# A change to a kernel

A Trainium2 kernel in raw Bass. Each change is traced through the code before it is run; then its result is given, and at the end why.

## The inputs

From the reference program:

~~~python
D_MODEL = 1024
BATCH = 1
SEQ = 256
DEPTH = 1
HG_HEADS = 8
HG_KEY_DIM = 128
HG_VAL_DIM = D_MODEL // HG_HEADS
HG_KEY = HG_HEADS * HG_KEY_DIM
HG_VAL = HG_HEADS * HG_VAL_DIM
HG_CHUNK = 64
SG_GROUPS = 8
SG_GROUP_DIM = 64
SG_WIDTH = SG_GROUPS * SG_GROUP_DIM
SG_CHUNK = 128
FFN_HIDDEN = ((8 * D_MODEL // 3 + 255) // 256) * 256
PLE_DIM = 256
EPS = 1e-6
IN_SPLITS = (HG_KEY, HG_KEY, HG_KEY, HG_VAL, HG_VAL, SG_WIDTH, SG_WIDTH, D_MODEL, D_MODEL)
N_IN = HG_KEY * 3 + HG_VAL * 2 + SG_WIDTH * 2 + D_MODEL * 2
DEPTH_2 = 2
N_MIXERS = 2
FOURIER_GROUPS = 4
FOURIER_GROUP_DIM = D_MODEL // FOURIER_GROUPS
RET_HEADS = 4
RET_QK_DIM = D_MODEL // RET_HEADS
RET_V_DIM = 2 * RET_QK_DIM
RET_CHUNK = 128
ROPE_BASE = 10000.0
D_FF = -(-8 * D_MODEL // (3 * 256)) * 256
_drawn_inputs = setup_inputs
def setup_inputs(seed=0):
    out = dict(first_inputs(seed))
    for name, value in second_inputs(seed + 1).items():
        if name != "x":
            out[name + "_2"] = value
    return out
def setup_inputs(seed=0):
    import zlib
    import numpy as np
    out = dict(_drawn_inputs(seed))
    spreads = {}
    factors = {'sg_b': 2.684,
     'sg_ln_b': 5.742,
     'b_ada_2': 6.359,
     'norm_mix_g_2': 8.0,
     'norm_ffn_g_2': 8.0,
     'final_norm_g_2': 2.824,
     'b_ada_final_2': 4.281}
    for name, (base, spread) in spreads.items():
        noise = np.random.default_rng([zlib.crc32(name.encode()), seed]).standard_normal(out[name].shape)
        drawn = base * np.exp(spread * noise) if base else spread * noise
        out[name] = __import__('jax').numpy.asarray(drawn.astype(out[name].dtype))
    for name, factor in factors.items():
        out[name] = (out[name] * factor).astype(out[name].dtype)
    return out
~~~

## The kernel

This version passes the check below. Parts that the changes do not touch are left out, as marked.

~~~python
from contextlib import ExitStack
import concourse.bass as bass
from concourse import mybir
F32 = mybir.dt.float32
F32R = mybir.dt.float32r
U8 = mybir.dt.uint8
ALU = mybir.AluOpType
ACT = mybir.ActivationFunctionType
AX = mybir.AxisListType
P = 128
S = 256
TT = S // P
# ... lines 13 to 17 left out
HEADS = 8
HH = HEADS // 2
# ... lines 20 to 28 left out
STAGES = [("zu", 2), ("zv", 2), ("qa", 2), ("fa", 2), ("ba", 2), ("zi", 4), ("zg", 4),
          ("qb", 2), ("fb", 2), ("bb", 2), ("ga", 4), ("gb", 4), ("wb", 2), ("wa", 4),
# ... lines 31 to 40 left out
BANKS = 4
# ... lines 42 to 72 left out
def plan_psum():
    use, u = {}, 0
    for name, n in [("zu", 1), ("zv", 1), ("qa", 1), ("fa", 1), ("ba", 1), ("zi", 2), ("zg", 2),
                    ("qb", 1), ("fb", 1), ("bb", 1), ("ga", 2), ("gb", 2), ("wb", 2), ("wa", 2),
# ... lines 77 to 82 left out
    table = [("norm0", 4, "split"), ("rstd", 1, "rows_read"), ("sgu", 2, "sgu_read"), ("pa", 16, "p_copied"),
             ("offa", 2, "off_copied"), ("pva", 2, "pv_read"), ("tb", 2, "split"), ("pb", 16, "p_copied"),
# ... lines 85 to 90 left out
             ("norm4", 4, "norm"), ("sc", 4, "sc_read"), ("rows2", 2, "row_copied"),
# ... lines 92 to 108 left out
USE, JOB, RELEASE, SPLIT = plan_psum()
def tile_job(name, t, half=0):
# ... lines 111 to 126 left out
def program(nc, stream, x, pT, cols, rows, sg_wT, masks, ident, dft, rot, decay, out):
    with ExitStack() as ctx:
        base = (nc.sbuf_base + 255) // 256 * 256
        def sb(name, kb, shape, dt=F32):
            return nc.alloc_sbuf_tensor_at(name, shape, dt, offset=int(base + kb * 1024))
# ... lines 132 to 139 left out
        ones_r = sb("ones", 172.53125, [P, P], F32R)
        ones = ones_r[:].bitcast(F32)
# ... lines 142 to 154 left out
        ga = sb("ga", 156, [P, TT, D])
        gb = sb("gb", 193.25, [P, TT, D])
        vv = sb("vv", 164, [P, TT, D])
        zg = sb("zg", 185.25, [P, TT, D])
        hgrow = sb("hgrow", 201.25, [P, 2, 512])
        msk = sb("msk", 205.25, [P, 8, P], U8)
        sgw = sb("sgw", 185.25, [P, HEADS, P])
        vg = sb("vg", 189.25, [P, TT, 512])
        lnrow = sb("lnrow", 193.25, [P, 2, 512])
        qf = sb("qf", 112, [P, HH, S])
        qb = sb("qb", 116, [P, HH, S])
        kf = sb("kf", 120, [P, HH, S])
        kb = sb("kb", 124, [P, HH, S])
        tf = sb("tf", 128, [P, HH, S])
# ... lines 169 to 174 stand in the diff
        mskf = sb("mskf", 88, [P, 8, P])
        osq = sb("osq", 88, [P, TT, 512])
        on = sb("on", 92, [P, TT, 512])
        prow = sb("prow", 185.25, [P, 2, D])
        praw = sb("praw", 193.25, [P, 2, S])
        pt = [sb("pt_hi", 195.25, [P, 2, S], F32R), sb("pt_lo", 197.25, [P, 2, S], F32R)]
        dg = [sb("dg_hi", 88, [P, KT, P], F32R), sb("dg_lo", 92, [P, KT, P], F32R)]
        dgb = [sb("dgb_hi", 185.25, [P, KT, P], F32R), sb("dgb_lo", 189.25, [P, KT, P], F32R)]
        modr = sb("modr", 174.3125, [P, 2, KT], F32R)
        prod = sb("prod", 92, [P, 2, TT, 256])
        csr = sb("csr", 112, [P, 2, 768])
        cs = [sb("cs_hi", 185.25, [P, 2, 768], F32R), sb("cs_lo", 191.25, [P, 2, 768], F32R)]
        grow = [sb("grow0", 201.25, [P, D]), sb("grow1", 197.25, [P, D])]
        tt = [sb("tt_hi", 112, [P, TT, 4, 2 * HALF], F32R), sb("tt_lo", 134, [P, TT, 4, 2 * HALF], F32R)]
# ... lines 189 to 204 left out
        tp = [ctx.enter_context(nc.psum_tensor(f"tp{i}", [P, 512], F32)) for i in range(BANKS)]
        warm = tp[BANKS - 1]
        sems = {}
        def sem(name):
            if name not in sems:
                sems[name] = ctx.enter_context(nc.semaphore(name))
            return sems[name]
# ... lines 212 to 223 left out
        evac = [sem("evac0"), sem("evac1")]
        tp_done = sem("tp_done")
# ... lines 226 to 241 left out
        x_again = [sem("x_again0"), sem("x_again1")]
        prow_in = sem("prow_in")
        p_in = sem("p_in")
        dft_in = sem("dft_in")
        rot_in = sem("rot_in")
        decay_in = sem("decay_in")
        out_done = sem("out_done")
        out_ready = sem("out_ready")
        fin_done = sem("fin_done")
        last_half = sem("last_half")
        consts = sem("consts")
        zg_done = sem("zg_done")
        step = sem("step")
        a_step = sem("a_step")
        lb_e = sem("lb_e")
# ... lines 257 to 262 stand in the diff
        hg_tot = sem("hg_tot")
        pv_sq = sem("pv_sq")
        a_out = sem("a_out")
        b_out = sem("b_out")
        merged = sem("merged")
        silu_done = sem("silu_done")
        pt_hi = sem("pt_hi")
        pt_done = sem("pt_done")
        sig_done = sem("sig_done")
        cs_hi = sem("cs_hi")
        cs_done = sem("cs_done")
        dg_done = sem("dg_done")
        rot_done = sem("rot_done")
        mix_done = sem("mix_done")
        mix_hi = sem("mix_hi")
# ... lines 278 to 291 left out
        def wait_evac(eng, use):
            eng.wait_ge(evac[use % 2], use // 2 + 1)
# ... lines 294 to 316 left out
        def _(pool):
# ... lines 318 to 337 left out
            pool.wait_ge(tp_done, JOB["ta"] + 4)
            pool.dma_start(prow[:].rearrange("p a b -> p (a b)"),
                           rows[2:4, :].rearrange("(o a) b -> o (a b)", o=1).to_broadcast([P, 2 * D])).then_inc(prow_in, 16)
            for t in range(TT):
                pool.wait_ge(tp_done, JOB["tm"] + 2 * t + 2)
# ... lines 343 to 351 left out
            pool.wait_ge(tp_done, JOB["rows1"] + 2)
# ... lines 353 to 359 left out
        def _(pe):
# ... lines 361 to 368 left out
            def claim(k):
                if k >= BANKS:
                    name, value = RELEASE[k - BANKS]
                    pe.wait_ge(sem(name), value)
# ... lines 373 to 467 left out
            def outer_by_pieces(w, n, use, src, before, after):
# ... lines 469 to 507 left out
                for c in range(n - 4, n):
                    part(c, 1, 768, D, tp[BANKS - 1][:, 0:256], n - 4).then_inc(w_used, 1)
            def tiles(a):
                return lambda part, k, t: a[part][:, k, t * P:(t + 1) * P]
            def turn(k, srcs):
                claim(k)
                for n, a in enumerate(srcs):
                    mm = pe.transpose(tp[k % BANKS][:, n * P:(n + 1) * P], a, idn[:, 0:P])
                mm.then_inc(tp_done, 1)
# ... lines 517 to 532 left out
            def gate_rows(name, n_done, dg=dg):
                pe.wait_ge(dg_done, n_done)
                for half in range(2):
                    k = JOB[name] + half
                    claim(k)
                    for part in range(2):
                        mm = pe.matmul(tp[k % BANKS][:], ones_r[:],
                                       dg[part][:, 4 * half:4 * half + 4, :].rearrange("p a b -> p (a b)"),
                                       start=(part == 0), stop=(part == 1))
                    mm.then_inc(tp_done, 1)
# ... lines 543 to 559 left out
                    outer_by_pieces(W0[name], GROUPS, USE[name], tiles(gt), before, after)
            def embed():
                pe.wait_ge(pt_done, 1)
                w = W0["ple"]
                wait_chunk(w)
                for n in range(4):
                    t, half = n // 2, n % 2
                    claim(JOB["ple"] + n)
                    for k in range(2):
                        for m, (a, b) in enumerate([(1, 0), (0, 0), (0, 1)]):
                            mm = pe.matmul(tp[(JOB["ple"] + n) % BANKS][:], pt[a][:, k, t * P:(t + 1) * P],
                                           wsp[b][:, w % WS, k * D + half * 512:k * D + half * 512 + 512],
                                           start=(k == 0 and m == 0), stop=(k == 1 and m == 2))
                    mm.then_inc(tp_done, 1)
                claim_pair(USE["ffn0"])
# ... lines 575 to 585 stand in the diff
                        for hd in range(HH):
                            mm = pe.matmul(tp[k % BANKS][:, hd * P:(hd + 1) * P], sk[:, hd, s * P:(s + 1) * P],
                                           sq[:, hd, s * P:(s + 1) * P], start=True, stop=True)
                        mm.then_inc(tp_done, 1)
            def across(half):
                pe.wait_ge(hg_qupd, 8 * half + 8)
                pe.wait_ge(hg_kupd, 7 * half + 7)
                job = JOB["offa" if half == 0 else "offb"]
                for s in range(2):
                    k = job + s
                    claim(k)
                    ks, qs = (kf, qf) if s == 0 else (kb, qb)
                    for hd in range(HH):
                        mm = pe.matmul(tp[k % BANKS][:, hd * P:(hd + 1) * P], ks[:, hd, s * P:(s + 1) * P],
                                       qs[:, hd, (1 - s) * P:(2 - s) * P], start=True, stop=True)
                    mm.then_inc(tp_done, 1)
            def values(half):
                pe.wait_ge(sem("p_copied"), 16 * half + 16)
                pe.wait_ge(sem("off_copied"), 2 * half + 2)
                for t in range(TT):
                    k = JOB["pva" if half == 0 else "pvb"] + t
                    claim(k)
                    for hd in range(HH):
                        for s in range(2):
                            mm = pe.matmul(tp[k % BANKS][:, hd * P:(hd + 1) * P], at[:, s, hd, t * P:(t + 1) * P],
                                           vv[:, s, (HH * half + hd) * P:(HH * half + hd + 1) * P],
                                           start=(s == 0), stop=(s == 1))
                    mm.then_inc(tp_done, 1)
# ... lines 614 to 707 left out
            for name in ("qa", "fa", "ba"):
                for c in range(2):
                    if name == "qa" and c == 0:
                        claim_pair(USE["qa"])
                        first_feat(W0["qa"], USE["qa"])
                    else:
                        feat(W0[name] + c, USE[name], c)
                    if name == "ba" and c == 0:
                        pe.wait_ge(ln_done, 2)
                        pe.wait_ge(sgu_in, 48)
                        for t in range(TT):
                            k = JOB["sgu"] + t
                            claim(k)
                            for gr in range(8):
                                mm = pe.matmul(tp[k % BANKS][:, gr * 64:(gr + 1) * 64], sgw[:, gr, :],
                                               vg[:, t, gr * 64:(gr + 1) * 64], start=True, stop=True)
                            mm.then_inc(tp_done, 1)
            levels(0, "zi")
            for n, name in enumerate(("qb", "fb", "bb")):
                for c in range(2):
# ... lines 728 to 730 left out
                    if n == 1 and c == 1:
                        pe.wait_ge(b_out, 2)
# ... lines 733 to 759 left out
            def features(name, t, normed):
                for gr in range(4):
# ... lines 762 to 764 left out
                    claim(k)
                    for d in range(2):
                        for n, (a, b) in enumerate(passes(ht, cs)):
                            mm = pe.matmul(tp[k % BANKS][:, 0:2 * HALF].rearrange("p (a b) -> p a b", a=2),
# ... lines 769 to 771 left out
                    mm.then_inc(tp_done, 1)
# ... lines 773 to 804 left out
            for c in range(4):
# ... lines 806 to 808 left out
                if c:
                    for hd in ((), (0,), (1, 2), (3,))[c]:
                        k = JOB["sc"] + hd
                        claim(k)
                        for s in range(2):
                            for d in range(2):
                                mm = pe.matmul(tp[k % BANKS][:, s * S:(s + 1) * S], kr[:, hd, d, s * P:(s + 1) * P],
                                               qr[:, hd, d, :], start=(d == 0), stop=(d == 1))
                        mm.then_inc(tp_done, 1)
# ... lines 818 to 822 left out
            for c in range(8):
# ... lines 824 to 828 left out
                if c < RH:
                    for t in range(TT):
                        k = JOB["av"] + 2 * c + t
                        claim(k)
                        for s in range(2):
                            for n, (a, b) in enumerate([(ar_lo, vr_hi[:, s, c * RV:(c + 1) * RV]),
                                                        (ar_hi, vr_hi[:, s, c * RV:(c + 1) * RV]), (ar_hi, vr_lo[c][:, s, :])]):
                                mm = pe.matmul(tp[k % BANKS][:], a[:, c, s, t * P:(t + 1) * P], b,
                                               start=(s == 0 and n == 0), stop=(s == 1 and n == 2))
                        mm.then_inc(tp_done, 1)
# ... lines 839 to 848 left out
        def _(act):
            sc = nc.scalar
            act.dma_start(idn[:], ident).then_inc(idn_in, 16)
            act.dma_start(col[:], cols).then_inc(col_in, 16)
            def split_hi(w):
# ... lines 854 to 859 left out
                sc.activation(w_hi[:, w % WS, :], raw[:, n % RAW, :], ACT.Copy).then_inc(hi_done, 1)
# ... lines 861 to 864 left out
            def evacuate(dst, use, func, scale=1.0, last=True):
                ins = sc.activation(dst, pair[use % 2][:], func, scale=scale)
                if last:
                    ins.then_inc(evac[use % 2], 1)
            def hi(k, dst, src=None):
                if src is None:
                    at_least(act, tp_done, k + 1)
                    src = tp[k % BANKS][:]
                sc.activation(dst, src, ACT.Copy).then_inc(t_hi, 1)
            def norm_squares(q, t, n_x):
                act.wait_ge(x_ready, n_x) if n_x else act.wait_ge(x_in[t], 16)
                sc.activation(xn[:, t, :], xres[:, t, :], ACT.Square, accum_out=st[:, q, 0, 0:1]).then_inc(ss_done, 1)
            def norm_scaled(name, t, scale, shift, dst, half=1):
                k = tile_job(name, t, half)
                act.wait_ge(tp_done, k + 1)
                if k in SPLIT:
                    at_least(act, lo_done, SPLIT[k] - 1)
                for m in range(4):
                    f = 4 * half + m
                    ins = sc.activation(dst[:, m * P:(m + 1) * P], tp[k % BANKS][:, m * P:(m + 1) * P], ACT.Identity,
# ... lines 885 to 897 left out
                norm_hi(name, t, 1)
            def post_squares(q, t, w, use, halves):
                if t == 0:
                    act.wait_ge(half_ready, halves)
                else:
                    pair_ready(w)
                sc.activation(xn[:, t, :].rearrange("p (a b) -> p a b", a=2), pair[(use + t) % 2][:], ACT.Square,
                              accum_out=st[:, q, 0, 0:1]).then_inc(ss_done, 1)
            def turned(k, dst, q, t):
                hi(k, dst[0][:, 4 * q:4 * q + 4, t * P:(t + 1) * P], _four(tp[k % BANKS][:], k))
            def turned_tile(name, dst, t):
                for q in range(2):
                    turned(JOB[name] + 2 * t + q, dst, q, t)
            def _four(a, k):
                act.wait_ge(tp_done, k + 1)
# ... lines 913 to 928 stand in the diff
                sc.activation(v[5][:, :, 1, :], v[3][:, :, 1, :], ACT.Copy).then_inc(hg_staged, 1)
            def across(half):
                for s in range(2):
                    k = JOB["offa" if half == 0 else "offb"] + s
                    act.wait_ge(tp_done, k + 1)
                    if half:
                        act.wait_ge(tp_done, JOB["pva"] + 2)
                    sc.activation(at[:, s, :, (1 - s) * P:(2 - s) * P], tp[k % BANKS][:].rearrange("p (a b) -> p a b", a=HH),
                                  ACT.Copy).then_inc(sem("off_copied"), 1)
            def value_squares(half):
                for t in range(TT):
                    k = JOB["pva" if half == 0 else "pvb"] + t
                    act.wait_ge(tp_done, k + 1)
                    if half:
                        act.wait_ge(a_out, 2)
                    sc.activation(osq[:, t, :], tp[k % BANKS][:], ACT.Square).then_inc(pv_sq, 1)
            def hidden_his(jobs, j):
                k = JOB[jobs] + j
                hi(k, gt[0][:, 2 * j:2 * j + 2, :], _two(tp[k % BANKS][:], k))
            def ffn(name, jobs):
                w, use = W0[name], USE[name]
                for j in range(GROUPS):
                    pair_ready(w + 2 * j + 1)
                    if j >= 2:
                        act.wait_ge(tp_done, JOB[jobs] + j - 1)
                    sc.activation(prod[:, j % 2, :, :], pair[(use + j) % 2][:, :, 0:256], ACT.Silu).then_inc(silu_done, 1)
# ... lines 955 to 958 left out
            def _two(a, k):
                act.wait_ge(tp_done, k + 1)
                return a.rearrange("p (a b) -> p a b", a=2)
            def gate_rows(name, row):
                for half in range(2):
                    k = JOB[name] + half
                    act.wait_ge(tp_done, k + 1)
                    sc.activation(row[:, half * 512:(half + 1) * 512], tp[k % BANKS][:], ACT.Copy).then_inc(sem("row_copied"), 1)
            def hi_piece(w, q):
                act.wait_ge((first_in, next_in)[w][q], 16)
                sc.activation(w_hi[:, w, q * 512:(q + 1) * 512], raw[:, w, q * 512:(q + 1) * 512],
                              ACT.Copy).then_inc(hi_done, 1)
            def scaled_hi(t, half):
                k = tile_job("norm0", t, half)
                act.wait_ge(tp_done, k + 1)
                for m in range(4):
                    f = 4 * half + m
                    ins = sc.activation(hx[0][:, f, t * P:(t + 1) * P], tp[k % BANKS][:, m * P:(m + 1) * P], ACT.Identity,
# ... lines 977 to 980 left out
            def scaled_gelu(dst, use):
                act.wait_ge(rstd_done, RQ["norm0"] + 2)
                for t in range(TT):
                    ins = sc.activation(dst[:, t, :], pair[use % 2][:, t, :], ACT.Gelu, scale=st[:, RQ["norm0"] + t, 2, 0:1])
                ins.then_inc(evac[use % 2], 1)
# ... lines 986 to 1002 left out
            sc.activation(lbt[:, 1, :], lbt[:, 0, :], ACT.Exp).then_inc(lb_e, 1)
            act.wait_ge(sem("rows_read"), 1)
            sc.activation(ht[0][:], xg[:], ACT.Copy).then_inc(hn_hi, 1)
# ... lines 1006 to 1009 left out
            pair_ready(3)
            scaled_gelu(vg, USE["zv"])
            tick(3)
            def head_gates(half):
                q, f, b = ("qa", "fa", "ba") if half == 0 else ("qb", "fb", "bb")
                tick(W0[q])
                if half:
                    act.wait_ge(tp_done, JOB["offa"] + 2)
                    across(0)
                pair_ready(W0[q] + 1)
                as4 = "p a (b s) -> p (a b) s"
                sc.activation(qf[:], pair[USE[q] % 2][:].rearrange(as4, b=2), ACT.Silu).then_inc(evac[USE[q] % 2], 1)
                if half == 0:
                    act.wait_ge(crow_in, 16)
                    sc.activation(crow[:], crow[:], ACT.Silu).then_inc(ca_done, 1)
# ... lines 1025 to 1031 stand in the diff
                sc.activation(kf[:], pair[USE[f] % 2][:].rearrange(as4, b=2), ACT.Sigmoid, scale=-1.0).then_inc(evac[USE[f] % 2], 1)
                tick(W0[f] + 1)
                tick(W0[b])
                if half:
                    for t in range(TT):
                        hi(JOB["tb"] + t, bt[0][:, t, :])
# ... lines 1038 to 1043 stand in the diff
                tick(w - 3)
                tick(w - 2)
                for half in range(2):
                    norm_scaled(name, 0, scale, shift, hb[:, tile_job(name, 0, half) % 2, :], half)
                    norm_hi(name, 0, half)
                tick(w - 1)
                norm_squares(q + 1, 1, n_x + 1)
                tick(w)
                norm_his(name, 1, scale, shift)
            def gated_chunks(half, name0, plan):
                for lv in range(8):
                    w = W0[name0] + lv
                    if lv % 2 == 1:
# ... lines 1057 to 1062 stand in the diff
                        stage_level(half, lv + 1)
            head_gates(0)
            gated_chunks(0, "zi", [(vv[:, :, 0:512], ACT.Copy), (vv[:, :, 512:1024], ACT.Copy),
                                   (zg[:, :, 0:512], ACT.Silu), (zg[:, :, 512:1024], ACT.Silu)])
            head_gates(1)
            gated_chunks(1, "ga", [(ga[:, :, 0:512], ACT.Sigmoid), (ga[:, :, 512:1024], ACT.Sigmoid),
                                   (gb[:, :, 0:512], ACT.Sigmoid), (gb[:, :, 512:1024], ACT.Sigmoid)])
            across(1)
            value_squares(1)
            tick(W0["wb"])
            turned_tile("ta", gt, 0)
            tick(W0["wb"] + 1)
            turned_tile("ta", gt, 1)
            tick(W0["wa"])
            turned_tile("tm", ht, 0)
# ... lines 1078 to 1082 left out
            def embedded(n):
                k = JOB["ple"] + n
                act.wait_ge(tp_done, k + 1)
                sc.activation(plex[:, n // 2, n % 2 * 512:(n % 2 + 1) * 512], tp[k % BANKS][:],
                              ACT.Copy).then_inc(sem("ple_read"), 1)
# ... lines 1088 to 1091 left out
            sc.activation(pt[0][:], praw[:], ACT.Copy).then_inc(pt_hi, 1)
# ... lines 1093 to 1121 left out
            sc.activation(cs[0][:], csr[:], ACT.Copy).then_inc(cs_hi, 1)
            w = W0["pleg"] + 3
            def dft_his(name, t, groups):
                for gr in groups:
                    k = JOB[name] + gr
                    act.wait_ge(tp_done, k + 1)
                    hi(k, tt[0][:, t, gr, :], tp[k % BANKS][:, 0:2 * HALF])
            for t in range(TT):
# ... lines 1130 to 1133 left out
                sc.activation(gsig[:, t, :].rearrange("p (a b) -> p a b", a=2), pair[(USE["pleg"] + t) % 2][:],
                              ACT.Sigmoid).then_inc(evac[(USE["pleg"] + t) % 2], 1)
# ... lines 1136 to 1147 left out
            def mix_his(groups):
                for gr in groups:
                    act.wait_ge(mix_done, gr + 1)
                    sc.activation(ht[0][:, 2 * gr:2 * gr + 2, :], mixed(gr).rearrange("p (a b) -> p a b", a=2),
                                  ACT.Copy).then_inc(mix_hi, 1)
# ... lines 1153 to 1165 left out
            def values(name, gr):
# ... lines 1167 to 1169 left out
                sc.activation(vr_hi[:, :, gr * RV:(gr + 1) * RV], pair[(USE[name] + c) % 2][:], ACT.Copy).then_inc(v_hi, 1)
# ... lines 1171 to 1175 left out
            def score_his(heads):
                for hd in heads:
                    act.wait_ge(sem("sc_read"), hd + 1)
                    sc.activation(ar_hi[:, hd, :, :], dt[:, hd, :, :], ACT.Copy).then_inc(ar_his, 1)
# ... lines 1180 to 1213 left out
            for n, (a, b) in enumerate(LAST):
                act.wait_ge(x_ready, 14 + n)
                sc.activation(xn[:, 1, a:b], xres[:, 1, a:b], ACT.Square,
                              accum_out=st[:, RQ["norm6"] + 1, 0, n:n + 1]).then_inc(ss_done, 1)
        @block.vector
        def _(dve):
            v = nc.vector
            steps = [0]
            def link(ins):
                steps[0] += 1
                ins.then_inc(step, 1)
                dve.wait_ge(step, steps[0])
            def as_f32(a):
                return a.bitcast(F32)
            whi32 = as_f32(w_hi[:])
            ht32, gt32, tt32 = as_f32(ht[0][:]), as_f32(gt[0][:]), as_f32(tt[0][:])
            def split_lo(w):
# ... lines 1231 to 1234 left out
                v.tensor_tensor(w_lo[:, w % WS, :], raw[:, n % RAW, :], whi32[:, w % WS, :],
                                ALU.subtract).then_inc(raw_done, 1)
            def ada(a):
                n = AT_RAW["a", a]
                wait_landed(dve, n)
                for half in range(2):
                    src = raw[:, n % RAW, half * D:(half + 1) * D]
                    ins = v.scalar_tensor_tensor(out=src, in0=src, scalar=1.0, in1=crow[:], op0=ALU.mult, op1=ALU.mult,
# ... lines 1243 to 1253 left out
            def mean(q):
                dve.wait_ge(ss_done, SS[q])
                v.tensor_scalar(st[:, q, 1, 0:1], st[:, q, 0, 0:1], 1.0 / D, EPS, ALU.mult, ALU.add).then_inc(ms_done, 1)
# ... lines 1257 to 1266 left out
            def scaled(name, t, scale, shift, dst, half=0):
                k = tile_job(name, t, half)
                dve.wait_ge(tp_done, k + 1)
                if k in SPLIT:
                    at_least(dve, lo_done, SPLIT[k] - 1)
                for m in range(4):
                    f = 4 * half + m
                    ins = v.tensor_scalar(dst[:, m * P:(m + 1) * P], tp[k % BANKS][:, m * P:(m + 1) * P],
                                          scale[:, f:f + 1], None if shift is None else shift[:, f:f + 1],
                                          ALU.mult, *(() if shift is None else (ALU.add,)))
                ins.then_inc(sem(RELEASE[k][0]), 1)
            def norm_lo(name, t, half):
# ... lines 1279 to 1281 left out
                v.tensor_tensor(ht[1][where], hb[:, k % 2, :].rearrange("p (k s) -> p k s", k=4), ht32[where],
                                ALU.subtract).then_inc(lo_done, 1)
# ... lines 1284 to 1291 left out
            def lo(k, dst, hi32, src):
                at_least(dve, t_hi, SPLIT[k] + 1)
                v.tensor_tensor(dst, src, hi32, ALU.subtract).then_inc(lo_done, 1)
            def turned(k, dst, hi32, q, t):
                where = (slice(None), slice(4 * q, 4 * q + 4), slice(t * P, (t + 1) * P))
                lo(k, dst[1][where], hi32[where], tp[k % BANKS][:].rearrange("p (k s) -> p k s", k=4))
# ... lines 1298 to 1300 left out
            def post(q, t, use, row):
                mean_square(q)
                p = (use + t) % 2
                v.scalar_tensor_tensor(out=two(xn[:, t, :]), in0=pair[p][:], scalar=st[:, q, 2, 0:1], in1=two(row),
                                       op0=ALU.mult, op1=ALU.mult).then_inc(evac[p], 1)
                wait_evac(dve, use + t)
                v.tensor_tensor(xres[:, t, :], xres[:, t, :], xn[:, t, :], ALU.add).then_inc(x_ready, 1)
            def gated_post(t, use, w, halves, row, rows):
# ... lines 1309 to 1311 left out
                v.tensor_tensor(two(xn[:, t, :]), pair[p][:], two(row), ALU.mult).then_inc(evac[p], 1)
                wait_evac(dve, use + t)
                v.tensor_tensor(xres[:, t, :], xres[:, t, :], xn[:, t, :], ALU.add).then_inc(x_ready, 1)
            def mod_columns(a, b, used):
                dve.wait_ge(raw_done, pieces_done(AT_RAW["a", used - 1]))
                link(v.tensor_tensor(mod[:, a:b], mod[:, a:b], colv("b_ada", a, b - a), ALU.add))
            def mod_scale(n, at_col, gain):
                link(v.scalar_tensor_tensor(out=moda[:, n, :], in0=mod[:, at_col:at_col + 8], scalar=1.0, in1=gain,
                                            op0=ALU.add, op1=ALU.mult))
            diagonals = [0]
            def gate_diagonals(gate, read=None, dg=dg):
                if read is not None:
                    dve.wait_ge(tp_done, read)
                at_least(dve, dg_done, diagonals[0])
                diagonals[0] += 1
                link(v.tensor_copy(modr[:, 0, :], gate))
                link(v.tensor_tensor(modr[:, 1, :], gate, as_f32(modr[:, 0, :]), ALU.subtract))
                for part in range(2):
                    ins = v.tensor_tensor(dg[part][:], idn[:, 0:P].unsqueeze(1).to_broadcast([P, KT, P]),
                                          as_f32(modr[:, part, :]).unsqueeze(2).to_broadcast([P, KT, P]), ALU.mult)
                ins.then_inc(dg_done, 1)
            def hidden_los(jobs, j):
                k = JOB[jobs] + j
                lo(k, gt[1][:, 2 * j:2 * j + 2, :], gt32[:, 2 * j:2 * j + 2, :], tp[k % BANKS][:].rearrange("p (a b) -> p a b", a=2))
            def ffn(name, jobs):
                w, use = W0[name], USE[name]
                for j in range(GROUPS):
                    dve.wait_ge(silu_done, GROUPS * int(name[-1]) + j + 1)
                    v.tensor_tensor(prod[:, j % 2, :, :], prod[:, j % 2, :, :], pair[(use + j) % 2][:, :, 256:512],
                                    ALU.mult).then_inc(evac[(use + j) % 2], 1)
# ... lines 1342 to 1347 left out
            def head_gates(half, read_banks):
                q, f, b = ("qa", "fa", "ba") if half == 0 else ("qb", "fb", "bb")
                def keys(d, name, kx):
                    wait_evac(dve, USE[name])
                    for hd in range(HH):
                        n = 8 * d + HH * half + hd
                        ins = v.tensor_scalar(kx[:, hd, :], kx[:, hd, :], lbt[:, 0, n:n + 1], None, ALU.mult)
                    return ins
                def gates(d, fx):
                    for hd in range(HH):
                        n = 8 * d + HH * half + hd
                        ins = v.tensor_scalar(fx[:, hd, :], fx[:, hd, :], lbt[:, 0, n:n + 1], lbt[:, 4, n:n + 1],
                                              ALU.mult, ALU.add)
                    link(ins)
                    link(v.tensor_scalar(fx[:], fx[:], TINY, None, ALU.max))
                tick(W0[f])
                keys(0, f, kf)
                gates(0, tf)
                tick(W0[f] + 1)
                read_banks()
                tick(W0[b])
# ... lines 1369 to 1377 stand in the diff
            def query_updates(half, lv):
                h = 1 << (lv - 1)
                nb = HH * S // (2 * h)
                qa, qc, fa, fc = [a[:].rearrange("p a (b two h) -> p (a b) two h", two=2, h=h) for a in (qf, qb, tf, tb)]
                dve.wait_ge(hg_qupd, 8 * half + lv)
                dve.wait_ge(hg_staged, 8 * half + lv + 1)
                if lv > 1:
                    dve.wait_ge(hg_tot, 6 * half + lv - 1)
                v.tensor_tensor(qa[:, :, 1, :], qa[:, :, 1, :], fa[:, :, 0, 0:1].to_broadcast([P, nb, h]), ALU.mult)
                v.tensor_tensor(qc[:, :, 0, :], qc[:, :, 0, :], fc[:, :, 1, 0:1].to_broadcast([P, nb, h]),
                                ALU.mult).then_inc(hg_qupd, 1)
            def key_updates(half, lv):
                h = 1 << (lv - 1)
                nb = HH * S // (2 * h)
                ka, kc, fa, fc = [a[:].rearrange("p a (b two h) -> p (a b) two h", two=2, h=h) for a in (kf, kb, tf, tb)]
                dve.wait_ge(hg_staged, 8 * half + lv + 1)
# ... lines 1394 to 1403 left out
            def take_scores(half, lv):
                for s in range(2):
                    k = JOB["pa" if half == 0 else "pb"] + 2 * lv + s
                    dve.wait_ge(tp_done, k + 1)
                    n = RELEASE[k][1]
                    if n > 2:
                        dve.wait_ge(sem("p_copied"), n - 2)
                    v.copy_predicated(at[:, s, :, s * P:(s + 1) * P], msk[:, lv:lv + 1, :].to_broadcast([P, HH, P]),
                                      tp[k % BANKS][:].rearrange("p (a b) -> p a b", a=HH)).then_inc(sem("p_copied"), 1)
            def head_squares(half, t):
                q = RQ["pva" if half == 0 else "pvb"] + t
                dve.wait_ge(pv_sq, 2 * half + t + 1)
                link(v.tensor_reduce(st[:, q, 0, :], osq[:, t, :].rearrange("p (a b) -> p a b", a=HH), AX.X, ALU.add))
                v.tensor_scalar(st[:, q, 1, :], st[:, q, 0, :], 1.0 / P, EPS, ALU.mult, ALU.add).then_inc(ms_done, 1)
            def head_outputs(half, t):
# ... lines 1419 to 1422 left out
                v.tensor_tensor(on[:, t, :].rearrange("p (a b) -> p a b", a=HH),
                                tp[k % BANKS][:].rearrange("p (a b) -> p a b", a=HH),
                                st[:, q, 2, :].unsqueeze(2).to_broadcast([P, HH, P]), ALU.mult).then_inc(sem("pv_read"), 1)
# ... lines 1426 to 1429 left out
            def lo_piece(w, q):
                part = slice(q * 512, (q + 1) * 512)
                dve.wait_ge(hi_done, PIECES * w + q + 1)
                v.tensor_tensor(w_lo[:, w, part], raw[:, w, part], whi32[:, w, part], ALU.subtract).then_inc(raw_done, 1)
            hx32 = as_f32(hx[0][:])
            def raw_lo(t, half):
                k = tile_job("norm0", t, half)
                first = k == JOB["norm0"]
                bank = pair[USE["zv"] % 2][:, 0, :] if first else tp[k % BANKS]
# ... lines 1439 to 1442 left out
                for m in range(4):
# ... lines 1444 to 1446 left out
                    ins = v.scalar_tensor_tensor(out=hx[1][:, f, tk], in0=bank[:, m * P:(m + 1) * P], scalar=mix_pre(f),
                                                 in1=hx32[:, f, tk], op0=ALU.mult, op1=ALU.subtract)
# ... lines 1449 to 1462 left out
            link(v.tensor_tensor(xg[:], hx32, as_f32(hx[1][:]), ALU.add))
# ... lines 1464 to 1467 left out
            v.tensor_tensor(lbt[:, 0, :], gamma, gamma, ALU.subtract).then_inc(lb_e, 1)
# ... lines 1469 to 1474 left out
            dve.wait_ge(tp_done, k + 1)
            v.tensor_tensor(xg[:], xg[:], tp[k % BANKS][:, 0:S].unsqueeze(1).to_broadcast([P, KT, S]),
# ... lines 1477 to 1479 left out
            v.tensor_tensor(ht[1][:], xg[:], ht32[:], ALU.subtract).then_inc(hn_done, 1)
            dve.wait_ge(lb_e, 2)
            link(v.reciprocal(lbt[:, 2, :], lbt[:, 1, :]))
            link(v.tensor_tensor(lbt[:, 3, :], lbt[:, 1, :], lbt[:, 2, :], ALU.mult))
            link(v.tensor_tensor(lbt[:, 4, :], lbt[:, 3, :], lbt[:, 3, :], ALU.subtract))
            link(v.tensor_scalar(lbt[:, 0, :], lbt[:, 4, :], -1.0, 1.0, ALU.mult, ALU.add))
# ... lines 1486 to 1489 left out
            for t in range(TT):
                link(v.bn_stats(bn[:, t, :], vg[:, t, :]))
                link(v.bn_aggr(mv[:, t, :], bn[:, t, :]))
                q = RQ["ln"] + t
                v.tensor_scalar(st[:, q, 1, 0:1], mv[:, t, 1:2], EPS, None, ALU.add).then_inc(ms_done, 1)
                dve.wait_ge(rstd_done, q + 1)
                link(v.tensor_scalar(vg[:, t, :], vg[:, t, :], mv[:, t, 0:1], st[:, q, 2, 0:1], ALU.subtract, ALU.mult))
                link(v.tensor_tensor(vg[:, t, :], vg[:, t, :], lnrow[:, 0, :], ALU.mult))
                v.tensor_tensor(vg[:, t, :], vg[:, t, :], lnrow[:, 1, :], ALU.add).then_inc(ln_done, 1)
                tick(3 + t)
            tick(5)
            def gate_positions():
                for t in range(TT):
                    k = JOB["sgu"] + t
                    dve.wait_ge(tp_done, k + 1)
                    v.tensor_tensor(vg[:, t, :].rearrange("p (a b) -> p a b", a=8), tp[k % BANKS][:].rearrange("p (a b) -> p a b", a=8),
                                    colv("sg_b", 0, 8).unsqueeze(2).to_broadcast([P, 8, 64]), ALU.add).then_inc(sem("sgu_read"), 1)
            def gate_u():
                for t in range(TT):
                    dve.wait_ge(sem("sgu_read"), t + 1)
                    v.tensor_tensor(u[:, t, :], u[:, t, :], vg[:, t, :], ALU.mult).then_inc(b_out, 1)
            dve.wait_ge(hg_in, 32)
            link(v.tensor_copy(msk[:], mskf[:]))
            dve.wait_ge(ca_done, 1)
# ... lines 1514 to 1526 stand in the diff
            tick(W0["qb"])
            dve.wait_ge(hg_in, 32)
            for half in range(2):
                wait_evac(dve, USE["zg"] + half)
                z = zg[:, :, half * 512:(half + 1) * 512]
                v.tensor_tensor(z, z, hgrow[:, half:half + 1, :].to_broadcast([P, TT, 512]), ALU.mult).then_inc(zg_done, 1)
            tick(W0["qb"] + 1)
            for t in range(TT):
                head_squares(0, t)
            for t in range(TT):
                head_outputs(0, t)
            def turned_b():
                for t in range(TT):
                    k = JOB["tb"] + t
                    lo(k, bt[1][:, t, :], as_f32(bt[0][:, t, :]), tp[k % BANKS][:])
            head_gates(1, turned_b)
            levels(1, "ga")
            def gated_b(t):
                ready(USE["wb"], t, W0["wb"] + 1, 1)
                wait_evac(dve, USE["gb"] + 1)
                v.tensor_tensor(two(gb[:, t, :]), two(gb[:, t, :]), pair[(USE["wb"] + t) % 2][:],
                                ALU.mult).then_inc(evac[(USE["wb"] + t) % 2], 1)
            def merge(t):
                ready(USE["wa"], t, W0["wa"] + 3, 2)
                p = (USE["wa"] + t) % 2
                v.tensor_tensor(two(ga[:, t, :]), two(ga[:, t, :]), pair[p][:], ALU.mult).then_inc(evac[p], 1)
                wait_evac(dve, USE["wa"] + t)
                v.tensor_tensor(ga[:, t, :], ga[:, t, :], gb[:, t, :], ALU.add).then_inc(merged, 1)
# ... lines 1555 to 1582 left out
            v.tensor_tensor(pt[1][:], praw[:], as_f32(pt[0][:]), ALU.subtract).then_inc(pt_done, 1)
# ... lines 1584 to 1614 left out
            v.tensor_tensor(cs[1][:], csr[:], as_f32(cs[0][:]), ALU.subtract).then_inc(cs_done, 1)
            w = W0["pleg"] + 3
            def dft_los(name, t, groups):
                for gr in groups:
                    k = JOB[name] + gr
                    lo(k, tt[1][:, t, gr, :], tt32[:, t, gr, :], tp[k % BANKS][:, 0:2 * HALF])
            for t in range(TT):
                wait_evac(dve, USE["pleg"] + t)
                dve.wait_ge(sem("ple_read"), 2 * t + 2)
                link(v.tensor_tensor(xn[:, t, :], plex[:, t, :], gsig[:, t, :], ALU.mult))
                if t:
                    dft_los("dft1", 0, (0,))
                v.tensor_tensor(xres[:, t, :], xres[:, t, :], xn[:, t, :], ALU.add).then_inc(x_ready, 1)
# ... lines 1628 to 1642 left out
            def mix_los(groups):
                for gr in groups:
                    dve.wait_ge(mix_hi, gr + 1)
                    v.tensor_tensor(ht[1][:, 2 * gr:2 * gr + 2, :], mixed(gr).rearrange("p (a b) -> p a b", a=2),
                                    ht32[:, 2 * gr:2 * gr + 2, :], ALU.subtract).then_inc(mix_lo, 1)
# ... lines 1648 to 1677 left out
            vr32 = as_f32(vr_hi[:])
            def value_los(name, gr):
                use = USE[name] + gr % 2
                dve.wait_ge(v_hi, gr + 1)
                v.tensor_tensor(vr_lo[gr][:], pair[use % 2][:], vr32[:, :, gr * RV:(gr + 1) * RV],
                                ALU.subtract).then_inc(evac[use % 2], 1)
# ... lines 1684 to 1688 left out
            for n, name in enumerate(("rq", "rk")):
                dst = qr if n == 0 else kr
                for m in range(2):
# ... lines 1692 to 1698 left out
                    v.tensor_tensor(rab[:, 1, :, :], src, rt[:, 1:2, :].to_broadcast([P, 4, S]), ALU.mult).then_inc(evac[use % 2], 1)
                    wait_evac(dve, use)
                    c, d = [rab[:, y, :, :].rearrange("p (a x) s -> p a x s", x=2) for y in range(2)]
                    v.tensor_tensor(dst[:, 2 * m:2 * m + 2, 0, :], c[:, :, 0, :], d[:, :, 1, :], ALU.subtract)
                    v.tensor_tensor(dst[:, 2 * m:2 * m + 2, 1, :], d[:, :, 0, :], c[:, :, 1, :], ALU.add).then_inc(rot_done, 1)
# ... lines 1704 to 1707 left out
            ar32 = as_f32(ar_hi[:])
            def score_los(heads):
                for hd in heads:
                    dve.wait_ge(ar_his, hd + 1)
                    v.tensor_tensor(ar_lo[:, hd, :, :], dt[:, hd, :, :], ar32[:, hd, :, :], ALU.subtract).then_inc(ar_done, 1)
            for c in range(4):
                for hd in ((), (0,), (1, 2), (3,))[c]:
                    k = JOB["sc"] + hd
                    dve.wait_ge(tp_done, k + 1)
                    v.tensor_tensor(dt[:, hd, :, :], tp[k % BANKS][:].rearrange("p (a b) -> p a b", a=2), dt[:, hd, :, :],
# ... lines 1718 to 1726 left out
            def gated_head(hd):
                dve.wait_ge(sem("av_read"), 2 * hd + 2)
                wait_evac(dve, USE["rg"] + hd)
                for t in range(TT):
                    z = gg[:, t, hd * RV:(hd + 1) * RV]
                    ins = v.tensor_tensor(z, z, yr[t][:, hd * RV:(hd + 1) * RV], ALU.mult)
# ... lines 1733 to 1737 left out
            for c in range(5):
# ... lines 1739 to 1741 left out
                if c < RH:
                    for t in range(TT):
                        k, q = JOB["av"] + 2 * c + t, RQ["av"] + 2 * c + t
                        dve.wait_ge(tp_done, k + 1)
                        link(v.bn_stats(bn[:, t, :], tp[k % BANKS][:]))
                        link(v.bn_aggr(mv[:, t, :], bn[:, t, :]))
                        v.tensor_scalar(st[:, q, 1, 0:1], mv[:, t, 1:2], EPS, None, ALU.add).then_inc(ms_done, 1)
                    for t in range(TT):
                        k, q = JOB["av"] + 2 * c + t, RQ["av"] + 2 * c + t
                        dve.wait_ge(rstd_done, q + 1)
                        v.tensor_scalar(yr[t][:, c * RV:(c + 1) * RV], tp[k % BANKS][:], mv[:, t, 0:1], st[:, q, 2, 0:1],
                                        ALU.subtract, ALU.mult).then_inc(sem("av_read"), 1)
# ... lines 1754 to 1785 left out
            def shifted(t, part):
                q = RQ["norm6"] + t
                return v.scalar_tensor_tensor(out=outb[:, t, part], in0=outb[:, t, part], scalar=st[:, q, 2, 0:1],
                                              in1=grow[0][:, part], op0=ALU.mult, op1=ALU.add)
# ... lines 1790 to 1798 left out
            for n, (a, b) in enumerate(LAST):
                final = n == len(LAST) - 1
                dve.wait_ge(w_used, w + GROUPS) if final else dve.wait_ge(last_half, n + 1)
                bank = tp[BANKS - 1][:, 0:256] if final else pair[use % 2][:, n, 0:b - a]
                link(v.tensor_tensor(xn[:, 1, a:b], bank, grow[1][:, a:b], ALU.mult))
                v.tensor_tensor(xres[:, 1, a:b], xres[:, 1, a:b], xn[:, 1, a:b], ALU.add).then_inc(x_ready, 1)
# ... lines 1805 to 1807 left out
                if n == 0:
                    link(v.tensor_scalar(st[:, q, 1, 1:2], st[:, q, 0, 0:1], 1.0 / D, EPS, ALU.mult, ALU.add))
                else:
                    c = 0 if final else n + 1
                    ins = v.scalar_tensor_tensor(out=st[:, q, 1, c:c + 1], in0=st[:, q, 0, n:n + 1], scalar=1.0 / D,
                                                 in1=st[:, q, 1, n:n + 1], op0=ALU.mult, op1=ALU.add)
                    ins.then_inc(ms_done, 1) if final else link(ins)
                if n == 1:
                    rest = slice(*LAST[2])
                    link(v.tensor_tensor(xn[:, 1, rest], pair[use % 2][:, 1, 256:512], grow[1][:, rest], ALU.mult))
                    link(v.tensor_tensor(xres[:, 1, rest], xres[:, 1, rest], xn[:, 1, rest], ALU.add))
# ... lines 1819 to 1861 left out
    for half, h in enumerate("ab"):
# ... lines 1863 to 1878 left out
    for lv in range(7):
# ... lines 1880 to 1911 left out
~~~

## The check

Each version is built for the chip and then run in the instruction-level simulator with its race detector on. The run must end, and the outputs must be finite and agree with the reference within bounds. A version can fail by a data race, a semaphore race, a deadlock, NaN or inf, wrong values, a read of memory that it has not written, or a refusal by the build. The simulator fills memory that was never written with NaN and refuses most reads of bytes that still belong to an earlier tile.

## Change 1, to the kernel above

~~~diff
--- before.py
+++ after.py
@@ -169,6 +169,7 @@
         tb = sb("tb", 132, [P, HH, S])
         sq = sb("sq", 136, [P, HH, S])
         sk = sb("sk", 140, [P, HH, S])
+        qk = [sb("qk_hi", 88, [P, HH, S], F32R), sb("qk_lo", 92, [P, HH, S], F32R)]
         at = sb("at", 144, [P, 2, HH, S])
         u = sb("u", 152, [P, TT, 512])
         bt = [sb("bt_hi", 181.25, [P, TT, 512], F32R), sb("bt_lo", 152, [P, TT, 512], F32R)]
@@ -257,6 +258,7 @@
         ca_done = sem("ca_done")
         ln_done = sem("ln_done")
         hg_sk0 = sem("hg_sk0")
+        hg_qk = sem("hg_qk")
         hg_staged = sem("hg_staged")
         hg_qupd = sem("hg_qupd")
         hg_kupd = sem("hg_kupd")
@@ -575,11 +577,21 @@
                 pe.matmul(pair[USE["ffn0"] % 2][:, 0, 0:16], ones[:], ones[:, 0:16], start=True, stop=True).then_inc(w_used, 1)
             def levels(half, name):
                 job = JOB["pa" if half == 0 else "pb"]
+                def own():
+                    pe.wait_ge(hg_qk, half + 1)
+                    for s in range(2):
+                        claim(job + s)
+                        for n in range(2):
+                            mm = pe.matmul(tp[(job + s) % BANKS][:], ones_r[:], qk[n][:, :, s * P:(s + 1) * P],
+                                           start=(n == 0), stop=(n == 1))
+                        mm.then_inc(tp_done, 1)
                 for lv in range(8):
                     wide_chunk(W0[name] + lv, USE[name] + lv // 2, lv % 2)
+                    if lv == 0:
+                        continue
+                    if lv == 1:
+                        own()
                     pe.wait_ge(hg_staged, 8 * half + lv + 1)
-                    if lv == 0:
-                        pe.wait_ge(hg_sk0, half + 1)
                     for s in range(2):
                         k = job + 2 * lv + s
                         claim(k)
@@ -913,16 +925,19 @@
                 return a.rearrange("p (k s) -> p k s", k=4)
             def stage_level(half, lv):
                 if lv == 0:
-                    if half:
-                        act.wait_ge(tp_done, JOB["pa"] + 16)
-                    act.wait_ge(evac[USE["qa" if half == 0 else "qb"] % 2], USE["qa" if half == 0 else "qb"] // 2 + 1)
-                    sc.activation(sq[:], qf[:], ACT.Copy).then_inc(hg_staged, 1)
+                    act.wait_ge(hg_sk0, half + 1)
+                    sc.activation(qk[0][:], sk[:], ACT.Copy).then_inc(hg_staged, 1)
                     return
                 h = 1 << (lv - 1)
                 v = [a[:].rearrange("p a (b two h) -> p (a b) two h", two=2, h=h) for a in (qf, qb, kf, kb, sq, sk)]
                 act.wait_ge(hg_qupd, 8 * half + lv)
                 at_least(act, hg_kupd, 7 * half + lv - 1)
-                act.wait_ge(tp_done, JOB["pa" if half == 0 else "pb"] + 2 * lv)
+                if lv > 1:
+                    act.wait_ge(tp_done, JOB["pa" if half == 0 else "pb"] + 2 * lv)
+                else:
+                    act.wait_ge(hg_qk, half + 1)
+                    if half:
+                        act.wait_ge(tp_done, JOB["pa"] + 16)
                 sc.activation(v[4][:, :, 1, :], v[0][:, :, 1, :], ACT.Copy)
                 sc.activation(v[4][:, :, 0, :], v[1][:, :, 0, :], ACT.Copy)
                 sc.activation(v[5][:, :, 0, :], v[2][:, :, 0, :], ACT.Copy)
@@ -1025,7 +1040,6 @@
                 tick(W0[q] + 1)
                 if half:
                     value_squares(0)
-                stage_level(half, 0)
                 tick(W0[f])
                 pair_ready(W0[f] + 1)
                 sc.activation(tf[:], pair[USE[f] % 2][:].rearrange(as4, b=2), ACT.Sigmoid)
@@ -1038,6 +1052,7 @@
                 pair_ready(W0[b] + 1)
                 sc.activation(tb[:], pair[USE[b] % 2][:].rearrange(as4, b=2), ACT.Sigmoid)
                 sc.activation(kb[:], pair[USE[b] % 2][:].rearrange(as4, b=2), ACT.Sigmoid, scale=-1.0).then_inc(evac[USE[b] % 2], 1)
+                stage_level(half, 0)
                 tick(W0[b] + 1)
             def boundary(w, q, name, n_x, scale, shift):
                 norm_squares(q, 0, n_x)
@@ -1057,6 +1072,8 @@
                         pair_ready(w)
                         dst, func = plan[lv // 2]
                         use = USE[name0] + lv // 2
+                        if half == 0 and lv == 5:
+                            act.wait_ge(b_out, 2)
                         evacuate(dst, use, func)
                     tick(w)
                     if lv < 7:
@@ -1369,9 +1386,11 @@
                 link(keys(1, b, kb))
                 if half:
                     dve.wait_ge(tp_done, JOB["pa"] + 16)
-                v.tensor_tensor(sk[:], kf[:], kb[:], ALU.add).then_inc(hg_sk0, 1)
+                link(v.tensor_tensor(sk[:], kf[:], kb[:], ALU.add))
+                v.tensor_tensor(sk[:], sk[:], qf[:], ALU.mult).then_inc(hg_sk0, 1)
                 gates(1, tb)
                 dve.wait_ge(hg_staged, 8 * half + 1)
+                v.tensor_tensor(qk[1][:], sk[:], as_f32(qk[0][:]), ALU.subtract).then_inc(hg_qk, 1)
                 link(v.tensor_tensor(qb[:], qf[:], tb[:], ALU.mult))
                 v.tensor_tensor(qf[:], qf[:], tf[:], ALU.mult).then_inc(hg_qupd, 1)
                 tick(W0[b] + 1)
@@ -1514,13 +1533,16 @@
             head_gates(0, gate_positions)
             def levels(half, name):
                 for lv in range(8):
-                    take_scores(half, lv)
+                    if lv == 1:
+                        take_scores(half, 0)
+                    if lv:
+                        take_scores(half, lv)
                     if 0 < lv < 7:
                         totals(half, lv)
                     if lv < 7:
                         query_updates(half, lv + 1)
                         key_updates(half, lv + 1)
-                    if half == 0 and lv == 0:
+                    if half == 0 and lv == 4:
                         gate_u()
                     tick(W0[name] + lv)
             levels(0, "zi")
~~~

### Trace

1. Hunks, in the diff's order.
 - SBUF: `qk_hi` at 88 and `qk_lo` at 92, each [P, 4, 256] F32R.
 - Semaphore `hg_qk` is added.
 - PE `levels`: level 0 becomes `own()`, a sum with `ones_r` into banks of `job`, `job+1`, run after wide chunk 1. The `hg_sk0` wait goes.
 - ACT `stage_level`: level 0 waits `hg_sk0` and copies `sk` to `qk[0]`. Level 1 waits `hg_qk`, and for half 1 `pa+16`.
 - ACT `head_gates`: the level 0 call moves behind the `kb` sigmoid.
 - ACT `gated_chunks`: a `b_out` wait at half 0, lv 5.
 - DVE `head_gates`: `sk` is multiplied by `qf`, and `qk[1]` is written.
 - DVE `levels`: `take_scores(half, 0)` moves to lv 1, `gate_u` to lv 4.

2. Arithmetic of level 0. The old product gave, for head hd and block s, `sum_d sk[d,i]*sq[d,j]`, with `sq` a copy of `qf`. The new one gives `sum_d sk[d,j]*qf[d,j]` in every row i. These agree only for i = j, so mask 0 must be the diagonal. The mask-building lines are left out. Level 1 has h = 1 and pairs neighbours inside blocks of two; levels 1 to 7 reach 128 positions, which leaves exactly i = j to level 0. The values agree under that structure. The ones are exact, and hi plus lo of the product is summed with start on n = 0 and stop on n = 1, one group over a full 2 KiB bank, which fits `first_mm` clearing the bank as the Trainium skill's PSUM page states.

3. Bytes 88 to 96 KiB, half 0. Each tensor is 4*256*4 = 4096 bytes. Printed neighbours are `mskf` (8*128*4 = 4096 at 88), `osq` at 88, `on` at 92, `dg` and `prod`. Does the ACT write of `qk_hi` overrun the mask? DVE runs `link(v.tensor_copy(msk[:], mskf[:]))` before `head_gates(0, ...)`, and ACT waits `hg_sk0 >= 1`, raised later on DVE. Closed. `qk_lo` at 92 precedes the first `on`. The allocations at lines 132 to 154 are left out, so an unseen early tenant of 92 cannot be excluded.

4. The same bytes, half 0 to half 1. `value_squares(0)` writes `osq` after `tp_done >= JOB["pva"]+1`, and PE issued and completed `own` for half 0 before that matmul. In half 1, `qk_hi` is written after `hg_sk0 >= 2`; DVE read `osq` in `head_squares(0, t)` ahead of `head_gates(1, turned_b)`, with links between. `qk_lo` is written by DVE after its `head_outputs(0, t)`; the reader of `on` stands in left-out lines 1426 to 1429. After half 1, `osq` waits on `pvb`, behind PE's read of `qk`.

5. First trip of the handshake, half 0. ACT: tb, kb sigmoids, evac, then waits `hg_sk0 >= 1`. DVE: `tick(W0["ba"])`, keys, linked add, product, `hg_sk0` = 1; then gates, wait `hg_staged >= 1`. ACT copies, `hg_staged` = 1. DVE subtracts, `hg_qk` = 1, then `hg_qupd` = 1. Does DVE need a later ACT tick first? Its `tick(W0[b])` pairs with ACT's `tick(W0[b])`, issued before the sigmoids, and `gate_positions` needs PE's sgu banks, computed after ba chunk 0. No cycle. Half 1: `turned_b` needs ACT's `hi(JOB["tb"]+t, ...)`, issued before the bb sigmoids; values become 2, 9, 2, 9.

6. New read of `qf` on DVE. It used to come after `hg_staged`; now it comes earlier. Uses are zu 0, zv 1, qa 2, fa 3, ba 4, so `wait_evac(dve, 4)` is `evac[0] >= 3`, which cannot be met without qa's increment from the `qf` Silu. In half 1, qb 9 and bb 11 share `evac[1]`. Ordered. The add into `sk` is linked before the product reads it; the DVE-only rewrites of `qf` come after another link.

7. Overwrites of `sk` and `sq`. ACT level 1 waits `hg_qupd >= 8*half+1` and `hg_qk >= half+1`, so DVE's subtraction has read `sk`. Its four copies cover both halves of every pair in `sq` and `sk`, so the removed full copy into `sq` leaves nothing unwritten. In half 1, the `pa+16` wait keeps `sq` away from PE's last reads; DVE keeps its own such wait before `sk`. For lv 2 the wait is `pa+4`, the four jobs of levels 0 and 1.

8. PE trips. lv 0: chunk only. lv 1: chunk, `own` waits `hg_qk >= 1`, claims pa+0, pa+1; then `hg_staged >= 2`, claims pa+2, pa+3. lv 2: claims pa+4, which needs the release of pa+0. The order of jobs is unchanged, so `RELEASE` values still match. DVE lv 0: `query_updates(0, 1)` waits `hg_staged >= 2`, given by ACT after its chunk 0 tick; then `tick(W0+0)`; lv 1 takes jobs 0 to 3 in order. The score reads need PE past chunk 1, whose low parts come from ticks already done, since the old lv 1 read needed the same chunk. pa+2 needs `sgu_read` 1, raised in `head_gates`. Last trip: ACT stages 7 at its lv 6, PE lv 7 uses `hg_staged >= 8`, and DVE takes jobs 14 and 15. The eight increments per half remain.

9. `gate_u` moved. `zg` spans 185.25 to 193.25 and `vg` 189.25 to 193.25, so a late `vg` read meets the `zg` evacuation. ACT writes `zg` first at lv 5, now behind `act.wait_ge(b_out, 2)`. Can DVE reach it? At lv 4 it needs PE scores of level 4 and `hg_staged >= 6`; ACT issues `stage_level(0, 5)` at its own lv 4. It can. The lv 7 evacuation follows in order. PE's `b_out` wait at fb is later still. `sgw` at 185.25 was read for sgu, already finished.

10. Operands of `own`. Both sides are F32R, K = 128, M = 128, N = 4*128 = 512, within one bank. The output is written as [P, 512] and the moving operand as a strided [P, 4, 128]. Elsewhere `features` rearranges its output to three dims. Does the builder want equal ranks? The element counts agree and the hardware walks patterns; the Trainium skill does not say what a builder demands. `ones_r` is set up in left-out lines; `gate_rows` uses it likewise, and its `consts` wait on PE is not printed.

11. DVE and ACT operands. The ACT copy fp32 to F32R in SBUF and the subtraction into F32R match the form of the `pt` split, legal for both. The two SBUF inputs start at partition 0.

12. Weighing. No printed fault is certain. The riskiest new access is the `zg` evacuation against the delayed `vg` read, closed by `act.wait_ge(b_out, 2)`; next is `qk_hi` over `mskf` and `osq`, closed by the `hg_sk0` wait. Remaining doubt lies in the rank of the matmul operands and in unseen tenants of 92 KiB. The forecast is a pass.

Verdict before the run: it passes the check (chance of passing: 82 in 100).

### Result

The version passed the check. It also gave the right result on a Trainium2 chip.

## Why change 1 passed

A near version read memory that it had not written, or went out of bounds:

~~~text
RuntimeError: Attempt to read data for sbuf tensor vg_81 (id: 38) accessed memory that's potentially conflicting with
  - zg_77 (line 131, 
~~~

From that version to this one:

~~~diff
--- before.py
+++ after.py
@@ -1073,4 +1073,6 @@
                         dst, func = plan[lv // 2]
                         use = USE[name0] + lv // 2
+                        if half == 0 and lv == 5:
+                            act.wait_ge(b_out, 2)
                         evacuate(dst, use, func)
                     tick(w)
@@ -1541,5 +1543,5 @@
                         query_updates(half, lv + 1)
                         key_updates(half, lv + 1)
-                    if half == 0 and lv == 7:
+                    if half == 0 and lv == 4:
                         gate_u()
                     tick(W0[name] + lv)
~~~

The easiest place to break is the move of `gate_u()` to a later level. By the printed offsets `zg` fills 185.25 to 193.25 KiB and `vg` fills 189.25 to 193.25. The lv 5 evacuation writes `zg[:, :, 0:512]`, whose t = 1 row covers 189.25 to 191.25, the bytes of `vg` row 0.

In the original kernel `gate_u` ran at DVE lv 0. ACT passed `act.wait_ge(hg_qupd, 8 * half + lv)` for later levels before its lv 5 write, and DVE raised those counts after `gate_u`. The near version ran `gate_u` at lv 7 with no `b_out` wait on ACT. Its message names a read of `vg` that meets `zg`; the likely pair is the `gate_u` read and the lv 5 Silu write.

Here `act.wait_ge(b_out, 2)` holds that write until both `gate_u` multiplications are complete. Up to `gate_u` at lv 4 the highest staging count DVE needs is `hg_staged >= 6`, which ACT gives by `stage_level(0, 5)` in its own lv 4, and the level 4 scores need no later staging, so the wait can be met. With the wait but `gate_u` still at lv 7, ACT would hold back staging that DVE needs: a deadlock by the code, not run. The rule that a read must not meet another tensor's newer bytes comes from the check and the message.

The trace in hindsight. The forecast was right. Step 9 decided it: it found the `zg` and `vg` overlap, the wait that orders it, and why lv 4 makes the wait reachable. Step 2 rested on the mask lines, step 3 on unseen tenants of 92 KiB, step 4 on an unseen reader of `on`, step 8 on unprinted ticks, and step 10 on the unprinted setup of `ones_r`. The pass settles the operand ranks in `own` for the builder, and the values of the level 0 rewrite within the bounds. It shows no conflict at 92 KiB in the simulator run, and the separate chip run gave the right result.

To carry over. When a compute read is moved later in a kernel with hand-placed overlapping buffers, find the next writer of those bytes and check that it is ordered behind the moved read, for example by a wait on a count raised by the moved read or by a later compute instruction of the same engine. Then check that the engine doing the read can reach it without anything the waiting writer issues afterwards.
